# A change to a kernel

A Trainium2 kernel in Tile. Each change is traced through the code before it is run; then its result is given, and at the end why.

## The reference

~~~python
import numpy as np
def setup_inputs():
    batch, heads, seq_q, seq_k = 16, 8, 256, 256
    return {
        "x": np.random.randn(batch, heads, seq_q, seq_k).astype(np.float32),
        "lengths": np.random.randint(seq_k // 2, seq_k, size=batch).astype(np.int32),
    }
def reference(x: np.ndarray, lengths: np.ndarray) -> np.ndarray:
    batch, heads, seq_q, seq_k = x.shape
    result = np.zeros_like(x)
    for b in range(batch):
        length = lengths[b]
        masked = x[b, :, :, :length].copy()
        masked = masked - np.max(masked, axis=-1, keepdims=True)
        exp_masked = np.exp(masked)
        result[b, :, :, :length] = exp_masked / np.sum(exp_masked, axis=-1, keepdims=True)
    return result.astype(np.float32)
import numpy as _np_drawn
_drawn = setup_inputs
def setup_inputs():
    _np_drawn.random.seed(256373062)
    return _drawn()
~~~

## The kernel

This version passes the check below.

~~~python
from contextlib import ExitStack
import concourse.bass as bass
import concourse.tile as tile
from concourse import bass_utils, mybir
from concourse._compat import with_exitstack
F32 = mybir.dt.float32
BF16 = mybir.dt.bfloat16
I32 = mybir.dt.int32
ALU = mybir.AluOpType
EXP = mybir.ActivationFunctionType.Exp
DVE = mybir.EngineType.DVE
ACT = mybir.EngineType.Activation
POOL = mybir.EngineType.Pool
@with_exitstack
def kernel_body(
    ctx: ExitStack,
    tc: tile.TileContext,
    x: bass.AP,
    lengths: bass.AP,
    out: bass.AP,
):
    nc = tc.nc
    P = nc.NUM_PARTITIONS
    batch, heads, seq_q, seq_k = x.shape
    rows = heads * seq_q
    assert rows % P == 0
    nt = rows // P
    half = nt // 2
    quarter = nt // 4
    x_f = x.rearrange("b h q k -> b (h q) k").rearrange("b (p t) k -> b p t k", p=P)
    out_f = out.rearrange("b h q k -> b (h q) k").rearrange("b (p t) k -> b p t k", p=P)
    slots = 8
    ahead = 4
    assert slots - ahead == 4 and batch % slots == 0
    widths = list(range(160, 248, 8))
    low = widths[0]
    mid = seq_k // 2
    big = 1.0e30
    def parts(b):
        if b == 0:
            cuts = [0, nt]
        elif b < 8:
            cuts = [0, half, half + quarter, nt]
        elif b < 13 or b == batch - 1:
            cuts = [0, half, nt]
        else:
            cuts = [0, nt]
        return [slice(i, j) for i, j in zip(cuts, cuts[1:])]
    pool = ctx.enter_context(tc.tile_pool(name="all", bufs=1))
    psum = ctx.enter_context(tc.tile_pool(name="psum", bufs=1, space=bass.MemoryType.PSUM))
    xt = pool.tile([P, slots, nt, seq_k], F32, name="xt")
    word64 = pool.tile([1, batch], mybir.dt.int64, name="word64")
    word = word64.bitcast(I32)
    len_b = pool.tile([1, batch], BF16, name="len_b")
    ones = pool.tile([1, P], BF16, name="ones")
    len_f = psum.tile([P, batch], F32, name="len_f")
    len_s = pool.tile([P, batch], F32, name="len_s")
    iota_i = pool.tile([P, seq_k], I32, name="iota_i")
    down = pool.tile([P, seq_k], F32, name="down")
    row_sum = pool.tile([P, batch, nt], F32, name="row_sum")
    inv_sum = pool.tile([P, batch, nt], F32, name="inv_sum")
    warm = pool.tile([P, 1], F32, name="warm")
    seed = pool.tile([1, 2], F32, name="seed")
    with tc.tile_critical(no_gpsimd_drain=True):
        sem = lambda n: ctx.enter_context(nc.semaphore(n))
        s_word = sem("s_word")
        s_ones = sem("s_ones")
        s_lenb = sem("s_lenb")
        s_lenf = sem("s_lenf")
        s_ld = [sem(f"s_ld{k}") for k in range(ahead + 1)]
        s_sw = [sem("s_sw0"), sem("s_sw1")]
        s_st = [sem("s_st0"), sem("s_st1")]
        s_iota = sem("s_iota")
        s_fill = sem("s_fill")
        s_v = sem("s_v")
        s_min = sem("s_min")
        s_exp = sem("s_exp")
        s_out = sem("s_out")
        def length(engine, at):
            return nc.values_load(
                at,
                engines=[engine],
                skip_runtime_bounds_check_because="compared with constants, never an address",
            )
        nc.scalar.dma_start(out=word64, in_=lengths[None, :]).then_inc(s_word, 16)
        for h in range(2):
            s = slice(h * half, (h + 1) * half)
            nc.sync.dma_start(out=xt[:, 0, s], in_=x_f[0, :, s]).then_inc(s_ld[h], 16)
        for b in range(1, ahead):
            nc.sync.dma_start(out=xt[:, b], in_=x_f[b]).then_inc(s_ld[b + 1], 16)
        nc.sync.wait_ge(s_exp, 3)
        for b in range(batch):
            s_b = s_st[b % 2]
            for s in parts(b):
                nc.sync.wait_ge(s_out, 2 * b + (s.stop - 1) // half + 1)
                if b >= 2 and s.start == 0:
                    nc.sync.wait_ge(s_b, 64 * (b // 2 + 1))
                nc.sync.dma_start(
                    out=out_f[b, :, s, :], in_=xt[:, b % slots, s, :]
                ).then_inc(s_b, 16 * ((s.stop - s.start) // quarter))
        for par in range(2):
            nc.sync.wait_ge(s_st[par], 64 * (batch // 2 + 1))
        def pick(v, n, slot, par, ws):
            if len(ws) == 1:
                w = ws[0]
                nc.gpsimd.dma_start(
                    out=xt[:, slot, :, :w], in_=x_n[:, n, :, :w]
                ).then_inc(s_sw[par], 16)
                return
            m = (len(ws) - 1) // 2
            with nc.gpsimd.If(v <= ws[m]):
                pick(v, n, slot, par, ws[: m + 1])
            with nc.gpsimd.Else():
                pick(v, n, slot, par, ws[m + 1 :])
        x_n = x_f.rearrange("b p t c -> p b t c")
        nc.gpsimd.iota(
            iota_i, pattern=[[1, seq_k]], base=0, channel_multiplier=0
        ).then_inc(s_iota, 1)
        nc.gpsimd.memset(ones, 1.0).then_inc(s_ones, 1)
        for par in range(2):
            nc.gpsimd.memset(seed[:, par : par + 1], 0.0).then_inc(s_st[par], 64)
        nc.gpsimd.wait_ge(s_v, 2)
        for b in range(ahead, slots):
            nc.gpsimd.memset(xt[:, b, :, low:], 0.0).then_inc(s_fill, 1)
        nc.gpsimd.wait_ge(s_word, 16)
        nc.gpsimd.wait_ge(s_fill, slots - ahead)
        nc.gpsimd.wait_ge(s_ld[ahead - 1], 16)
        with nc.Fori(0, (batch - ahead) // 2, 1, engines=[POOL]) as q:
            for par in range(2):
                n = 2 * q + (ahead + par)
                v_len = length(POOL, word[0:1, bass.ds(2 * n, 1)])
                with nc.gpsimd.If(q >= 1):
                    nc.gpsimd.wait_ge(s_sw[par], 16 * q)
                    nc.gpsimd.wait_ge(s_st[par], 64 * q)
                pick(v_len, bass.ds(n, 1), bass.ds(n % slots, 1), par, widths + [seq_k])
        nc.tensor.wait_ge(s_ones, 1)
        nc.tensor.wait_ge(s_lenb, 1)
        nc.tensor.matmul(len_f, lhsT=ones, rhs=len_b, start=True, stop=True).then_inc(s_lenf, 1)
        v = 0
        def step(ins):
            nonlocal v
            v += 1
            ins.then_inc(s_v, 1)
        nc.vector.wait_ge(s_iota, 1)
        step(
            nc.vector.tensor_scalar(
                out=down, in0=iota_i, scalar1=0.5, scalar2=-big, op0=ALU.add, op1=ALU.mult
            )
        )
        nc.vector.wait_ge(s_word, 16)
        nc.vector.tensor_copy(out=len_b, in_=word[:, ::2]).then_inc(s_lenb, 1)
        nc.vector.wait_ge(s_lenf, 1)
        step(
            nc.vector.tensor_scalar(
                out=len_s, in0=len_f, scalar1=big, scalar2=None, op0=ALU.mult
            )
        )
        nc.vector.wait_ge(s_v, v)
        def clip(b, s, lo, hi):
            t = xt[:, b % slots, s, lo:hi]
            return nc.vector.scalar_tensor_tensor(
                out=t,
                in0=down[:, None, lo:hi].to_broadcast([P, s.stop - s.start, hi - lo]),
                scalar=len_s[:, b : b + 1],
                in1=t,
                op0=ALU.add,
                op1=ALU.min,
            )
        def mask(b, s):
            v_len = length(DVE, word[0:1, 2 * b : 2 * b + 1])
            if b == 0:
                nc.vector.wait_ge(s_ld[s.start // half], 16)
            elif b < ahead:
                nc.vector.wait_ge(s_ld[b + 1], 16)
            else:
                nc.vector.wait_ge(s_sw[b % 2], 16 * ((b - ahead) // 2 + 1))
            with nc.vector.If(v_len < mid):
                clip(b, s, 0, mid)
            clip(b, s, mid, seq_k).then_inc(s_min, (s.stop - s.start) // half)
        def divide(b, h):
            s = slice(h * half, (h + 1) * half)
            nc.vector.wait_ge(s_exp, 2 * b + h + 1)
            step(nc.vector.reciprocal(out=inv_sum[:, b, s], in_=row_sum[:, b, s]))
            nc.vector.wait_ge(s_v, v)
            t = xt[:, b % slots, s, :]
            nc.vector.tensor_tensor(
                out=t,
                in0=t,
                in1=inv_sum[:, b, s, None].to_broadcast([P, half, seq_k]),
                op=ALU.mult,
            ).then_inc(s_out, 1)
        mask(0, slice(0, half))
        mask(0, slice(half, nt))
        for b in range(batch):
            at = 0 if b == batch - 2 else 2 if b == batch - 3 else 1 if b == 0 or b >= ahead else 0
            for h in range(3):
                if h == at and b + 1 < batch:
                    mask(b + 1, slice(0, nt))
                if h < 2:
                    divide(b, h)
        nc.scalar.activation(out=warm, in_=nc.const_aps.tensor(0.0, (P, 1), F32), func=EXP)
        x_h = xt.rearrange("p s (h j) c -> p (s h) j c", h=2)
        sum_h = row_sum.rearrange("p b (h j) -> p (b h) j", h=2)
        with nc.Fori(0, 2 * batch, 1, engines=[ACT]) as i:
            nc.scalar.wait_ge(s_min, i + 1)
            at = bass.ds(i % (2 * slots), 1)
            for j in range(half):
                e = x_h[:, at, j, :]
                ins = nc.scalar.activation(
                    out=e, in_=e, func=EXP, accum_out=sum_h[:, bass.ds(i, 1), j]
                )
            ins.then_inc(s_exp, 1)
_INS = ['x', 'lengths']
_OUTS = [((16, 8, 256, 256), 'float32')]
def kernel(**inputs):
    import numpy as _np
    import concourse.bacc as _bacc
    import concourse.tile as _tile
    from concourse import mybir as _mybir
    from concourse.bass_utils import run_bass_kernel_spmd as _run
    nc = _bacc.Bacc("TRN2", target_bir_lowering=False, num_devices=1)
    arrays, args = {}, []
    for name in _INS:
        a = _np.ascontiguousarray(inputs[name])
        if a.dtype.kind in "iu":
            a = a.astype(_np.int64)
        arrays[f"in_{name}_dram"] = a
        args.append(nc.dram_tensor(f"in_{name}_dram", a.shape, _mybir.dt.from_np(a.dtype), kind="ExternalInput").ap())
    for i, (shape, dtype) in enumerate(_OUTS):
        dt = _mybir.dt.from_np(_np.dtype(dtype))
        args.append(nc.dram_tensor(f"out_{i}_dram", shape, dt, kind="ExternalOutput").ap())
    with _tile.TileContext(nc) as tc:
        kernel_body(tc, *args)
    r = _run(nc, [arrays], core_ids=[0])
    got = tuple(r.results[0][f"out_{i}_dram"] for i in range(len(_OUTS)))
    return got[0]
~~~

## The check

Each version is built for the chip and then run in the instruction-level simulator with its race detector on. The run must end, and the outputs must be finite and agree with the reference within bounds. A version can fail by a data race, a semaphore race, a deadlock, NaN or inf, wrong values, a read of memory that it has not written, or a refusal by the build. The simulator fills memory that was never written with NaN and refuses most reads of bytes that still belong to an earlier tile. Tile gives a tile its slot at its first write; tiles of one tag take their slots in the order in which the code first writes them, while other ready work may be reordered; a deadlock over slots is found when the kernel is built. The race detector takes semaphore waits and drains, with what follows from them, as order. Queue order serves between TensorE's matmuls and transposes, except in the row-tile case below; on another engine it does not order a compute instruction's write after an earlier compute instruction's read, whatever the distance. It also counts as data races, when nothing orders them, two engines on one PSUM bank and 32-partition quadrant, reads included; two matmuls from different row tiles of one tiling mode into one bank and quadrant; and two Pool instructions in which different Q7 cores both read or both write the same 16 partitions, the cores being counted from each operand's start partition. A wait on an engine's compute instruction covers its earlier compute instructions. Most reads of SBUF or PSUM bytes last written under another tensor's name are refused, padding included.

## Change 1, to the kernel above

~~~diff
--- before.py
+++ after.py
@@ -41,7 +41,7 @@
             cuts = [0, nt]
         elif b < 8:
             cuts = [0, half, half + quarter, nt]
-        elif b < 13 or b == batch - 1:
+        elif b != batch - 3:
             cuts = [0, half, nt]
         else:
             cuts = [0, nt]
@@ -61,15 +61,18 @@
     inv_sum = pool.tile([P, batch, nt], F32, name="inv_sum")
     warm = pool.tile([P, 1], F32, name="warm")
     seed = pool.tile([1, 2], F32, name="seed")
+    spare = pool.tile([16, 64], F32, name="spare")
+    sem = lambda n: ctx.enter_context(nc.semaphore(n))
+    s_st = [sem("s_st0"), sem("s_st1")]
+    s_spare = sem("s_spare")
+    probes = [4, 7, 8, 12, 14, 15]
     with tc.tile_critical(no_gpsimd_drain=True):
-        sem = lambda n: ctx.enter_context(nc.semaphore(n))
         s_word = sem("s_word")
         s_ones = sem("s_ones")
         s_lenb = sem("s_lenb")
         s_lenf = sem("s_lenf")
         s_ld = [sem(f"s_ld{k}") for k in range(ahead + 1)]
         s_sw = [sem("s_sw0"), sem("s_sw1")]
-        s_st = [sem("s_st0"), sem("s_st1")]
         s_iota = sem("s_iota")
         s_fill = sem("s_fill")
         s_v = sem("s_v")
@@ -88,6 +91,10 @@
             nc.sync.dma_start(out=xt[:, 0, s], in_=x_f[0, :, s]).then_inc(s_ld[h], 16)
         for b in range(1, ahead):
             nc.sync.dma_start(out=xt[:, b], in_=x_f[b]).then_inc(s_ld[b + 1], 16)
+        for k in probes:
+            nc.sync.dma_start(
+                out=spare[:k, : 36 + k], in_=x_f[0, :k, 0, : 36 + k]
+            ).then_inc(s_spare, 16)
         nc.sync.wait_ge(s_exp, 3)
         for b in range(batch):
             s_b = s_st[b % 2]
@@ -98,8 +105,6 @@
                 nc.sync.dma_start(
                     out=out_f[b, :, s, :], in_=xt[:, b % slots, s, :]
                 ).then_inc(s_b, 16 * ((s.stop - s.start) // quarter))
-        for par in range(2):
-            nc.sync.wait_ge(s_st[par], 64 * (batch // 2 + 1))
         def pick(v, n, slot, par, ws):
             if len(ws) == 1:
                 w = ws[0]
@@ -210,6 +215,10 @@
                     out=e, in_=e, func=EXP, accum_out=sum_h[:, bass.ds(i, 1), j]
                 )
             ins.then_inc(s_exp, 1)
+    with tc.tile_critical(no_gpsimd_drain=True):
+        for par in range(2):
+            nc.sync.wait_ge(s_st[par], 64 * (batch // 2 + 1))
+        nc.sync.wait_ge(s_spare, 16 * len(probes))
 _INS = ['x', 'lengths']
 _OUTS = [((16, 8, 256, 256), 'float32')]
 def kernel(**inputs):
~~~

### Trace

1. The diff, hunk by hunk.
 - `parts`: the test `b < 13 or b == batch - 1` becomes `b != batch - 3`. It touches the store slices of `xt` and the increments of `s_st`.
 - New tile `spare` `[16, 64]` F32. `sem` and `s_st` move ahead of the critical section, and `s_spare` and `probes = [4, 7, 8, 12, 14, 15]` are new.
 - The old `s_st = [...]` line inside the critical section goes.
 - Six new DMAs on SP write `spare[:k, : 36 + k]` from `x_f[0, :k, 0, : 36 + k]`, each adding 16 to `s_spare`.
 - The two final SP waits on `s_st` leave the first critical section.
 - A second critical section holds those waits plus `nc.sync.wait_ge(s_spare, 16 * len(probes))`.

2. Store slices. rows = 8·256 = 2048 and P = 128, so nt = 16, half = 8, quarter = 4. `b < 8` is tested first, so b = 1..7 keep cuts 0, 8, 12, 16. b = 8..12 and b = 15 had halves and still do. b = 13 = batch - 3 keeps `[0, nt]`. Only b = 14 changes, from one DMA to two.
 For b = 14 the first half waits `s_out >= 28 + 7//8 + 1 = 29` and the second waits `28 + 15//8 + 1 = 30`. `divide(14, 0)` is the 29th increment of `s_out` and `divide(14, 1)` the 30th, both on DVE in order. The increments are 16·(8//4) = 32 each, 64 in total as before. The data are complete before each read.

3. Do the `s_st` totals still meet every wait exactly? The seed memset gives 64. b = 0 needs no wait. At b = 2, `64 * (2 // 2 + 1)` = 128 = seed + store 0. At b = 14 the wait is 64·8 = 512 = 64 + 7·64 (stores 0, 2, ..., 12). After b = 14 the value is 576 = 64·9, which equals `64 * (batch // 2 + 1)`. Parity 1 ends the same way after b = 15. The two halves of b = 14 are in flight together, but the only later wait on that semaphore is for the full 576, so no partial count can meet it. The Pool waits reach 64·q with q at most 5, that is 320, long passed before b = 14 is issued. The changed slicing therefore adds no semaphore ambiguity.

4. Slot reuse by the Pool loads. At q = 2, n = 8 and slot 0; the wait is `s_st[0] >= 128`, seed plus store 0. At q = 5, n = 14 and slot 6; 320 = 64 + stores 0, 2, 4, 6. Store 6 has read slot 6 by then. Neither the load nor the wait was altered, and `s_st` being created earlier changes only where the Python object is made. `sem` enters the same `ctx`, which closes after both critical sections, so the semaphores live long enough.

5. `spare` space and legality. xt takes 8·16·256·4 = 131072 bytes per partition, and spare adds 256 bytes; growth is small. The widest probe is k = 15: 15 partitions of 16 and 51 columns of 64, inside the tile. The source `x_f[0, :15, 0, :51]` is inside `[128, 16, 256]`. Both sides are F32 of shape [k, 36+k], with no cast on an HWDGE queue. Nothing reads `spare`, so unwritten bytes are no concern.

6. The probe semaphore. Six DMAs at 16 each give 96; the only wait is `16 * len(probes)` = 96, which requires every increment. With k = 7 or 15 fewer than 16 engines move data, but the Trainium skill's page on DMA states that the issuing sequencer writes the remaining 16 - k, so each transfer still adds 16. Intermediate mixing of increments from different DMAs does not matter to a wait for the full total.

7. Do the probe DMAs conflict with each other? The first writes `spare[:4, :40]`. The second writes `spare[:7, :43]`, which contains the first rectangle entirely. The third writes `[:8, :44]`, then `[:12, :48]`, `[:14, :50]`, `[:15, :51]`. Each contains all the previous ones, so partitions 0..3, columns 0..39 are written six times.
 The lines between two consecutive probes are none: the body is only
 `nc.sync.dma_start(out=spare[:k, ...], ...).then_inc(s_spare, 16)`.
 SP has no `wait_ge` on `s_spare` until the second critical section, after all six are issued. The next wait is `nc.sync.wait_ge(s_exp, 3)`, also after all six, and it says nothing of their completion.

8. Can the shared SP queue order those writes? The Trainium skill's page "DMA: Bandwidth & Descriptors" says that two DMAs through the same engine are not ordered: descriptors start in order, but an earlier one need not have finished its write when a later one completes, and nothing orders transfers across the 16 engines. The number of engines also varies with the leading dimension (4, 7, 8, 12, 14, 15); perhaps a given partition can be served by different engines in successive probes. The completion semaphore is the only order available, and it is not waited on in between. The equal source values make the bytes harmless, since each destination element comes from the same element of x; the overlap is still two writes of the same SBUF memory with nothing between them. The detector counts accesses, not values.

9. Could the Tile dependency tracking insert a wait between probes? The DMAs are inside `tc.tile_critical(no_gpsimd_drain=True)`, the section for custom synchronization, where this kernel writes all its own waits. Its semaphores `s_ld`, `s_sw` and `s_st` exist because none are supplied there. No printed line supplies one for `spare`.

10. The second critical section. Its SP waits need `s_st` at 576 and `s_spare` at 96; the increments come from the first section's stores and probes, which SP issues earlier if the sections keep source order. Were they swapped, SP would wait for stores it has not issued. The second section touches no tile, so only scheduling priority keeps it behind; both are ready from the start and the earlier one is first in the code. This remains a lesser risk. With source order kept, the stores finish before the kernel ends.

11. Reads of x by the probes overlap reads by the loads of batch 0; reads in DRAM do not conflict. No other instruction touches `spare`.

12. Weighing. The store split, the semaphore totals and the space hold. The section order is a possible hang but an unlikely one. The nested writes of `spare` by six unwaited DMAs are unordered on every schedule and occur near the start, before SP's first wait. The forecast is a data race reported on `spare` between the k = 4 and k = 7 probes.

Verdict before the run: it fails with a data race (chance of passing: 17 in 100).

### Result

The version failed with a data race.

~~~text
RaceCondition: Single-core race (core 0)
WRITE(spare_73) without proper synchronization with prior op WRITE(spare_73) that updates s_spare to 16, but this WRITE only waited on s_spare >= 0. Both are SDMA packets (numbered per (queue, engine) ring, over the whole run, in the order their producers registered them): prior is packets on HWDGE queue of SP (qSPDynamicHW) engines 0,1,2,3 (#5 on engine 0); current is packets on HWDGE queue of SP (qSPDynamicHW) engines 0,1,2,3,4,5,6 (#6 on engine 0): same ring (engine 0), but no packet from #5 up to (not including) #6 carries DMB or WB, and a bit on the later packet itself orders nothing befo [cut]
Prior Instruction I-82 :  SP DMACopy out=[dt.float32@spare_73_set:[[64, 4], [1, 40]]] in=[dt.float32@in_x_dram_set:[[4096, 4], [1, 40]]] queue=qSPDynamicHW mode=Copy oob_is_err=True cce_op=AluOpType.bypass single_packet=False ant_dge_precooked=True  update:S[s_spare]+=16
Current Instruction I-83 :  SP DMACopy out=[dt.float32@spare_73_set:[[64, 7], [1, 43]]] in=[dt.float32@in_x_dram_set:[[4096, 7], [1, 43]]] queue=qSPDynamicHW mode=Copy oob_is_err=True cce_op=AluOpType.bypass single_packet=False ant_dge_precooked=True  update:S[s_spare]+=16
~~~

## Trying a fix

Step 7 found this: prior I-82 is the k = 4 probe ([64, 4], [1, 40]) and current I-83 the k = 7 probe ([64, 7], [1, 43]), both writing `spare`, with I-83 waiting only for `s_spare` >= 0. Separate columns for all six probes cure every nested pair.

~~~diff
--- before.py
+++ after.py
@@ -62,5 +62,5 @@
     warm = pool.tile([P, 1], F32, name="warm")
     seed = pool.tile([1, 2], F32, name="seed")
-    spare = pool.tile([16, 64], F32, name="spare")
+    spare = pool.tile([16, 6, 64], F32, name="spare")
     sem = lambda n: ctx.enter_context(nc.semaphore(n))
     s_st = [sem("s_st0"), sem("s_st1")]
@@ -92,7 +92,7 @@
         for b in range(1, ahead):
             nc.sync.dma_start(out=xt[:, b], in_=x_f[b]).then_inc(s_ld[b + 1], 16)
-        for k in probes:
+        for j, k in enumerate(probes):
             nc.sync.dma_start(
-                out=spare[:k, : 36 + k], in_=x_f[0, :k, 0, : 36 + k]
+                out=spare[:k, j, : 36 + k], in_=x_f[0, :k, 0, : 36 + k]
             ).then_inc(s_spare, 16)
         nc.sync.wait_ge(s_exp, 3)
~~~

Each probe writes its own block of 64 columns, at most 51 of them, so no two probes share a byte and none needs a wait. `spare` grows from 256 to 1536 bytes per partition, which is small beside 131072 for `xt`. The six increments still make 96. The remaining risk is the second critical section, which the race hid: it touches no tile, so its place after the first rests on source order. Chance of passing: 84 in 100.

The patched version passed the check.

The pass confirms that disjoint blocks of `spare` remove the conflict with no wait between the six probes, and the second critical section ends as placed; the patched version was not run on a chip. The patch cures the fault, and adds no wait. It gives up only the shared rectangle, for 1280 more bytes per partition. The split store of b = 14 passed with it but was not tested alone.

## Why change 1 failed

The rule comes from the message and the skill page "DMA: Bandwidth & Descriptors": on one ring descriptors start in order but may finish their writes out of order, so the shared ring does not order two writes of the same bytes, and a wait on the completion semaphore does. Before the change the SP loads filled separate slots or halves of `xt`, so they needed no such wait.

By the code, a chip's output would not be harmed, since nothing reads `spare`; the missing order is real. Not run on a chip.

The trace in hindsight. Step 7 decided it, and step 8 supplied the rule.

One supporting remark in step 8, "a given partition can be served by different engines in successive probes", is a guess that the case does not need, and here a wrong one: each probe puts one partition on each of its k engines, from engine 0 up. The message reports the conflict within the same ring on engine 0, so the race needs no change of engine.

Step 10's doubt about the order of the two critical sections also rested on a guess about scheduling. The patched version keeps the second section with all its waits and ends, which settles that doubt for the simulator. Steps 2 and 3 hold as well: the patched version keeps the split store of b = 14 with its total of 576.

To carry over. When a loop of raw DMAs in a critical section writes one scratch tile, intersect the destinations of every two trips, not only of consecutive ones, and where they overlap look for a completion wait between them. A final wait for the full total, one shared queue, or equal source values does not order the writes.
